# A change to a kernel

A Trainium2 kernel in Tile for eight cores. Each change is traced through the code before it is run; then its result is given, and at the end why.

## The inputs

From the reference program:

~~~python
D_MODEL = 1024
BATCH = 1
SEQ = 1024
DEPTH = 1
PLE_DIM = 256
HG_HEADS = 4
HG_DK = 128
HG_DV = 128
HG_KW = HG_HEADS * HG_DK
HG_VW = HG_HEADS * HG_DV
HG_CHUNK = 64
FOX_HEADS = 8
FOX_DH = 64
FOX_W = FOX_HEADS * FOX_DH
FOX_BLOCK = 128
D_FF = ((-(-8 * D_MODEL // 3) + 255) // 256) * 256
EPS = 1e-6
OFF_HG_Q = 0
OFF_HG_F = OFF_HG_Q + HG_KW
OFF_HG_I = OFF_HG_F + HG_KW
OFF_HG_G = OFF_HG_I + HG_VW
OFF_FOX_Q = OFF_HG_G + HG_VW
OFF_FOX_K = OFF_FOX_Q + FOX_W
OFF_FOX_V = OFF_FOX_K + FOX_W
OFF_FOX_F = OFF_FOX_V + FOX_W
OFF_GATE = OFF_FOX_F + FOX_HEADS
IN_COLS = OFF_GATE + 2 * D_MODEL
kernel_name = "hgrn2_fox_gated_hybrid"
_drawn_inputs = setup_float32
def setup_float32(seed: int = 0) -> dict:
    key = jax.random.key(0)
    ks = jax.random.split(key, 24)
    f32 = jnp.float32
    def w(k, shape, fan_in):
        return jax.random.normal(k, shape, f32) * (fan_in ** -0.5)
    def gain(k, shape):
        return 1.0 + 0.02 * jax.random.normal(k, shape, f32)
    return {
        "x": jax.random.normal(ks[0], (BATCH, SEQ, D_MODEL), f32),
        "p": jax.random.normal(ks[1], (DEPTH, BATCH, SEQ, PLE_DIM), f32),
        "norm_mix_g": gain(ks[2], (DEPTH, D_MODEL)),
        "w_in": w(ks[3], (DEPTH, D_MODEL, IN_COLS), D_MODEL),
        "hg_lb_logits": 0.1 * jax.random.normal(ks[4], (DEPTH + 1, HG_KW), f32),
        "hg_onorm_g": gain(ks[5], (DEPTH, HG_DV)),
        "fox_f_bias": jax.random.uniform(ks[6], (DEPTH, FOX_HEADS), f32, minval=1.0, maxval=4.0),
        "fox_q_norm_g": gain(ks[7], (DEPTH, FOX_DH)),
        "fox_k_norm_g": gain(ks[8], (DEPTH, FOX_DH)),
        "w_branch_a": w(ks[9], (DEPTH, HG_VW, D_MODEL), HG_VW),
        "w_branch_b": w(ks[10], (DEPTH, FOX_W, D_MODEL), FOX_W),
        "w_out": w(ks[11], (DEPTH, D_MODEL, D_MODEL), D_MODEL),
        "norm_ffn_g": gain(ks[12], (DEPTH, D_MODEL)),
        "w_ffn_gate": w(ks[13], (DEPTH, D_MODEL, D_FF), D_MODEL),
        "w_ffn_up": w(ks[14], (DEPTH, D_MODEL, D_FF), D_MODEL),
        "w_ffn_down": w(ks[15], (DEPTH, D_FF, D_MODEL), D_FF),
        "norm_ple_g": gain(ks[16], (DEPTH, D_MODEL)),
        "w_ple_gate": w(ks[17], (DEPTH, D_MODEL, D_MODEL), D_MODEL),
        "w_ple_proj": w(ks[18], (DEPTH, PLE_DIM, D_MODEL), PLE_DIM),
    }
def setup_float32(seed=0):
    import zlib
    import numpy as np
    out = dict(_drawn_inputs(seed))
    spreads = {}
    factors = {'norm_mix_g': 5.052,
     'hg_lb_logits': 8.0,
     'hg_onorm_g': 7.57,
     'fox_q_norm_g': 8.0,
     'fox_k_norm_g': 8.0,
     'norm_ffn_g': 14.751,
     'norm_ple_g': 200.0,
     'w_ple_gate': 22.848,
     'p': 8.0,
     'w_ple_proj': 8.0}
    for name, (base, spread) in spreads.items():
        noise = np.random.default_rng([zlib.crc32(name.encode()), seed]).standard_normal(out[name].shape)
        drawn = base * np.exp(spread * noise) if base else spread * noise
        out[name] = __import__('jax').numpy.asarray(drawn.astype(out[name].dtype))
    for name, factor in factors.items():
        out[name] = (out[name] * factor).astype(out[name].dtype)
    return out
def setup_inputs():
    return {k: jnp.asarray(v).astype(jnp.bfloat16) for k, v in setup_float32(0).items()}
~~~

## The kernel

This version passes the check below.

~~~python
import numpy as np
import ml_dtypes
import concourse.bass as bass
import concourse.tile as tile
from concourse import mybir
BF = mybir.dt.bfloat16
FH = mybir.dt.float16
F32 = mybir.dt.float32
U8 = mybir.dt.uint8
AF = mybir.ActivationFunctionType
ALU = mybir.AluOpType
AX = mybir.AxisListType
EPS = 1e-6
def input_shard_spec():
    return {}
def _tables():
    i = np.arange(128)
    s, t = i[:, None], i[None, :]
    neg = -1e30
    idn = np.eye(128, dtype=np.float32)
    mask_n = np.where(t > s, neg, 0.0)
    mask_t = np.where(t < s, neg, 0.0)
    bfc = np.concatenate([idn, mask_n, mask_t], 1).astype(ml_dtypes.bfloat16)
    fhc = idn.astype(np.float16)
    tri = (s <= t).astype(np.float32)
    f32c = np.concatenate([tri, np.ones((128, 128), np.float32)], 1)
    m8 = (s // 16 == t // 16) & (s % 16 < 8) & (t % 16 >= 8)
    d8 = (s // 8 == t // 8) & (s <= t)
    u8c = np.concatenate([m8, d8], 1).astype(np.uint8)
    half = (np.arange(8) >= 4).astype(np.float32).reshape(1, 8)
    return bfc, fhc, f32c, u8c, half
def kernel(tc, ins, outs):
    nc = tc.nc
    V, S, P, T = nc.vector, nc.scalar, nc.gpsimd, nc.tensor
    pid = nc.partition_id()
    half = pid // 4
    oth = ((pid + 4) % 8) // 4
    head = pid % 4
    out = outs[0]
    D = bass.ds
    x = ins["x"][0]
    w_in = ins["w_in"][0]
    bfc_d, fhc_d, f32c_d, u8c_d, half_d = [nc.inline_tensor(a, name=n) for a, n in zip(_tables(), ["c_bf", "c_fh", "c_f32", "c_u8", "c_half"])]
    from contextlib import ExitStack
    st = ExitStack()
    with st:
        const = st.enter_context(tc.tile_pool(name="const", bufs=1))
        ring = st.enter_context(tc.tile_pool(name="ring", bufs=10))
        ps = st.enter_context(tc.tile_pool(name="ps", bufs=1, space=bass.MemoryType.PSUM))
        mix = ExitStack()
        mx = mix.enter_context(tc.tile_pool(name="mix", bufs=1, side="right"))
        early = ExitStack()
        ea = early.enter_context(tc.tile_pool(name="early", bufs=1))
        def psm():
            return ps.tile([128, 512], F32, name="m", tag="m", bufs=6)
        def pst(dt=FH):
            return ps.tile([128, 8, 128], dt, name="t", tag="t", bufs=2)
        bfc = const.tile([128, 384], BF, name="bfc")
        fhc = const.tile([128, 128], FH, name="fhc")
        f32c = const.tile([128, 256], F32, name="f32c")
        u8c = const.tile([128, 256], U8, name="u8c")
        halfc = const.tile([128, 1], F32, name="halfc")
        gainr = const.tile([26, 128], BF, name="gainr")
        gain = const.tile([128, 26], F32, name="gain")
        xo = const.tile([128, 1024], BF, name="xo")
        po = const.tile([128, 256], BF, name="po")
        fqg = const.tile([128, 64], BF, name="fqg")
        fkg = const.tile([128, 64], BF, name="fkg")
        gg = const.tile([128, 64], F32, name="gg")
        fb = const.tile([128, 1], BF, name="fb")
        ong = const.tile([128, 128], BF, name="ong")
        idb, idh = bfc[:, 0:128], fhc[:, :]
        nhalf = const.tile([128, 8], F32, name="nhalf")
        zc = const.tile([128, 1], F32, name="zc")
        V.memset(nhalf[:], -0.5)
        V.memset(zc[:], 0.0)
        wraw = ea.tile([128, 8, 706], BF, name="wraw")
        wv = w_in.rearrange("(k p) c -> p k c", p=128)
        V.memset(wraw[:, :, 321:322], 0.0)
        xs = [ea.tile([128, 1024], BF, name="xt", tag="xt", bufs=8) for _ in range(8)]
        def load_x(i):
            base = (half if i < 4 else oth) * 512 + (i % 4) * 128
            nc.sync.dma_start(out=xs[i][:], in_=x[D(base, 128), :])
        def load_w(eng, o, src, n):
            eng.dma_start(out=wraw[:, :, o : o + n], in_=wv[:, :, D(src, n)])
        sp = nc.sync
        S.dma_start(out=bfc[:], in_=bfc_d[:, :])
        load_x(0)
        S.dma_start(out=gainr[0:8, :], in_=ins["norm_mix_g"][0].rearrange("(k p) -> k p", p=128))
        S.dma_start(out=gainr[24:26, :], in_=ins["hg_lb_logits"][:, D(head * 128, 128)])
        load_w(sp, 0, 2048 + pid * 64, 64)
        load_w(sp, 64, 2560 + pid * 64, 64)
        load_w(sp, 128, 3072 + pid * 64, 64)
        load_w(sp, 192, 1024 + head * 128, 128)
        load_w(sp, 320, 3584 + pid, 1)
        load_w(sp, 322, 1536 + head * 128, 128)
        sp.dma_start(out=fqg[:], in_=ins["fox_q_norm_g"][0:1, :].to_broadcast([128, 64]))
        sp.dma_start(out=fkg[:], in_=ins["fox_k_norm_g"][0:1, :].to_broadcast([128, 64]))
        sp.dma_start(out=fb[:], in_=ins["fox_f_bias"][0:1, D(pid, 1)].to_broadcast([128, 1]))
        load_x(1)
        load_x(2)
        load_x(3)
        for n, k in enumerate(["norm_ffn_g", "norm_ple_g"]):
            sp.dma_start(out=gainr[8 * n + 8 : 8 * n + 16, :], in_=ins[k][0].rearrange("(k p) -> k p", p=128))
        load_w(sp, 578, 512 + head * 128, 128)
        load_w(sp, 450, head * 128, 128)
        load_x(4)
        load_x(5)
        sp.dma_start(out=ong[:], in_=ins["hg_onorm_g"][0:1, :].to_broadcast([128, 128]))
        load_x(6)
        load_x(7)
        pay_a = const.tile([128, 8, 128], FH, name="pay_a")
        pay_b = const.tile([128, 8, 64], FH, name="pay_b")
        rcv_a = const.tile([128, 8, 128], FH, name="rcv_a")
        rcv_b = const.tile([128, 8, 64], FH, name="rcv_b")
        sga = const.tile([128, 2048], FH, name="sga")
        pp = const.tile([128, 1024], FH, name="pp")
        hg = const.tile([128, 8, 128], FH, name="hg")
        def wtile(pieces, pool=None):
            t = (pool or ring).tile([128, 8, 512], BF, name="w", tag="w")
            for dst, src in pieces(t):
                nc.sync.dma_start(out=dst, in_=src)
            return t
        kp = lambda ap: ap.rearrange("(k p) c -> p k c", p=128)
        def w_gu(n, pool=None):
            return wtile(lambda t: [(t[:, :, 0:256], kp(ins["w_ffn_gate"][0][:, n * 256 : n * 256 + 256])), (t[:, :, 256:512], kp(ins["w_ffn_up"][0][:, n * 256 : n * 256 + 256]))], pool)
        def w_dn(n, pool=None):
            m = 4 if n < 5 else 2
            return wtile(lambda t: [(t[:].rearrange("p (k a) c -> p k (a c)", a=2)[:, 0:m, :], kp(ins["w_ffn_down"][0][n * 512 : n * 512 + m * 128, :]))], pool)
        def w_gate(n):
            return wtile(lambda t: [(t[:], kp(w_in[:, 3592 + n * 512 : 4104 + n * 512]))])
        wgate = [w_gate(0), w_gate(1)]
        sp.dma_start(out=halfc[:], in_=half_d[0:1, D(pid, 1)].to_broadcast([128, 1]))
        sp.dma_start(out=f32c[:], in_=f32c_d[:, :])
        sp.dma_start(out=u8c[:], in_=u8c_d[:, :])
        sp.dma_start(out=po[:], in_=ins["p"][0][0][D(pid * 128, 128), :])
        wgate += [w_gate(2), w_gate(3)]
        wpp = wtile(lambda t: [(t[:].rearrange("p a b -> p (a b)")[:, 0:2048].rearrange("p (k c) -> p k c", k=2), kp(ins["w_ple_proj"][0]))])
        sp.dma_start(out=xo[:], in_=x[D(pid * 128, 128), :])
        wbr = [wtile(lambda t, n=n: [(t[:].rearrange("p (k a) c -> p k (a c)", a=2), kp(ins[n][0]))]) for n in ("w_branch_a", "w_branch_b")]
        wout = [wtile(lambda t, n=n: [(t[:], kp(ins["w_out"][0][:, n * 512 : n * 512 + 512]))]) for n in range(2)]
        wgu, wdn = {}, {}
        wgu[0] = w_gu(0)
        V.tensor_copy(fhc[:], bfc[:, 0:128])
        gps = pst(BF)
        T.transpose(gps[:, 0, 0:8], gainr[0:8, :], bfc[0:8, 0:8])
        V.tensor_copy(gain[:, 0:8], gps[:, 0, 0:8])
        wsc = mx.tile([128, 8, 706], FH, name="wsc")
        def scale_w(a, b):
            for k in range(8):
                V.tensor_scalar(wsc[:, k, a:b], wraw[:, k, a:b], gain[:, k : k + 1], None, ALU.mult)
        hT = mx.tile([128, 8, 1024], FH, name="hT")
        qx = mx.tile([128, 8, 64], FH, name="qx")
        kx = mx.tile([128, 8, 64], FH, name="kx")
        vv = mx.tile([128, 8, 192], FH, name="vv")
        vf = mx.tile([128, 8, 65], FH, name="vf")
        gs = mx.tile([128, 4, 128], FH, name="gs")
        lgl = mx.tile([128, 8], F32, name="lgl")
        qT = mx.tile([67, 1024], FH, name="qT")
        kT = mx.tile([67, 1024], FH, name="kT")
        ss = mx.tile([128, 8], F32, name="ss")
        rs = mx.tile([128, 8], F32, name="rs")
        rq = mx.tile([128, 8, 2], F32, name="rq")
        def stat(i):
            S.activation(pp[:], xs[i][:], AF.Square, scale=1.0 / 32, accum_out=ss[:, i : i + 1])
            P.tensor_scalar(rs[:, i : i + 1], ss[:, i : i + 1], EPS, None, ALU.add)
            P.tensor_tensor(out=rs[:, i : i + 1], in0=rs[:, i : i + 1], in1=nhalf[:, 0:1], op=ALU.pow)
        def norm(i):
            xn = ea.tile([128, 1024], FH, name="xn", tag="xn", bufs=2)
            V.tensor_scalar(xn[:], xs[i][:], rs[:, i : i + 1], None, ALU.mult)
            tp = pst()
            for k in range(8):
                T.transpose(tp[:, k, :], xn[:, k * 128 : (k + 1) * 128], idh)
            sl = hT[:, :, i * 128 : (i + 1) * 128]
            if i % 2:
                S.copy(sl, tp[:])
            else:
                V.tensor_copy(sl, tp[:])
        def proj(i):
            pa = psm()
            n = 450 if i < 4 else 321
            for k in range(8):
                T.matmul(pa[:, 0:n], hT[:, k, i * 128 : (i + 1) * 128], wsc[:, k, 0:n], start=(k == 0), stop=(k == 7))
            for h in range(2):
                j2 = mx.tile([128, 64], FH, name="j2", tag="j2", bufs=2)
                S.activation(j2[:], pa[:, h * 64 : h * 64 + 64], AF.Square, scale=0.125, accum_out=rq[:, i, h : h + 1])
            P.tensor_scalar(rq[:, i, :], rq[:, i, :], EPS, None, ALU.add)
            P.tensor_tensor(out=rq[:, i, :], in0=rq[:, i, :], in1=nhalf[:, 0:2], op=ALU.pow)
            S.copy(vv[:, i, :], pa[:, 128:320])
            if i < 4:
                S.activation(gs[:, i, :], pa[:, 322:450], AF.Sigmoid)
            V.tensor_scalar(lgl[:, i : i + 1], pa[:, 320:321], fb[:], None, ALU.add)
            V.scalar_tensor_tensor(qx[:, i, :], pa[:, 0:64], rq[:, i, 0:1], gg[:], ALU.mult, ALU.mult)
            V.tensor_scalar(kx[:, i, :], pa[:, 64:128], rq[:, i, 1:2], None, ALU.mult)
            if i < 4:
                V.tensor_tensor(out=gs[:, i, :], in0=gs[:, i, :], in1=pa[:, 322:450], op=ALU.mult)
        def fox_t(lh):
            o = half if lh == 0 else oth
            tp = pst()
            for i in range(4):
                T.transpose(tp[0:64, i, :], qx[:, lh * 4 + i, :], idh)
                T.transpose(tp[0:64, 4 + i, :], kx[:, lh * 4 + i, :], idh)
            V.tensor_copy(qT[0:64, D(o * 512, 512)].rearrange("p (i t) -> p i t", i=4), tp[0:64, 0:4, :])
            V.tensor_copy(kT[0:64, D(o * 512, 512)].rearrange("p (i t) -> p i t", i=4), tp[0:64, 4:8, :])
            V.tensor_copy(vf[:, D(o * 4, 4), 0:64], vv[:, lh * 4 : lh * 4 + 4, 0:64])
        lb = const.tile([128, 2], F32, name="lb")
        ldif = const.tile([128, 1], F32, name="ldif")
        noml = const.tile([128, 1], F32, name="noml")
        for i in range(2):
            stat(i)
        norm(0)
        scale_w(0, 192)
        scale_w(192, 450)
        V.tensor_tensor(out=gg[:], in0=fqg[:], in1=fkg[:], op=ALU.mult)
        V.tensor_scalar(gg[:], gg[:], 0.125, None, ALU.mult)
        norm(1)
        proj(0)
        stat(2)
        stat(3)
        norm(2)
        proj(1)
        norm(3)
        stat(4)
        proj(2)
        scale_w(578, 706)
        scale_w(450, 578)
        gps = pst(BF)
        T.transpose(gps[:, 0, 0:26], gainr[:], bfc[0:26, 0:26])
        V.tensor_copy(gain[:, 8:26], gps[:, 0, 8:26])
        V.tensor_tensor(out=ldif[:], in0=gain[:, 24:25], in1=gain[:, 25:26], op=ALU.subtract)
        S.activation(lb[:, 0:1], ldif[:], AF.Sigmoid)
        S.activation(lb[:, 1:2], ldif[:], AF.Sigmoid, scale=-1.0)
        V.tensor_scalar(noml[:], lb[:, 1:2], -1.0, None, ALU.mult)
        proj(3)
        stat(5)
        Bo = mx.tile([128, 513], F32, name="Bo")
        B2 = mx.tile([128, 513], F32, name="B2")
        ko = mx.tile([128, 512], FH, name="ko")
        ke = mx.tile([128, 512], FH, name="ke")
        sg = mx.tile([128, 512], F32, name="sg")
        sq = mx.tile([128, 512], FH, name="sq")
        qs = mx.tile([128, 512], FH, name="qs")
        qe = mx.tile([128, 512], FH, name="qe")
        k2 = mx.tile([128, 512], FH, name="k2")
        dec = mx.tile([128, 4], F32, name="dec")
        kn = mx.tile([128, 4, 128], FH, name="kn")
        kn2 = mx.tile([128, 3, 128], FH, name="kn2")
        kv = mx.tile([128, 384], F32, name="kv")
        Ss = [mx.tile([128, 128], F32, name="S%d" % j) for j in range(4)]
        Sb = [mx.tile([128, 128], BF, name="Sb%d" % j) for j in range(4)]
        X = {w: mx.tile([128, 512], FH, name="X%d" % w) for w in (64, 32, 16, 8)}
        qd = mx.tile([128, 512], BF, name="qd")
        kd = mx.tile([128, 512], BF, name="kd")
        zt = mx.tile([128, 128], FH, name="zt")
        V.memset(zt[:], 0.0)
        V.memset(Bo[:, 0:1], 0.0)
        V.memset(vf[:, :, 64:65], 1.0)
        V.memset(qT[64:67, :], 1.0)
        V.memset(qT[64:65, :], 0.0)
        def dtile():
            return mx.tile([128, 512], F32, name="d", tag="d", bufs=2)
        def win(ap, w):
            return ap.rearrange("p (n w) -> p n w", w=w)
        Bt = Bo[:, 1:513]
        def diff(eng, w, first):
            d = dtile()
            eng.tensor_tensor(out=win(d[:], w), in0=win(Bt, w), in1=Bo[:, first:513:w].unsqueeze(2).to_broadcast([128, 512 // w, w]) if first else Bo[:, 0:512:w].unsqueeze(2).to_broadcast([128, 512 // w, w]), op=ALU.subtract)
            return d
        def H_in():
            pf = psm()
            for k in range(8):
                T.matmul(pf[:], wsc[:, k, 578:706], hT[:, k, 0:512], start=(k == 0), stop=(k == 7))
            S.activation(sg[:], pf[:], AF.Sigmoid)
            pq = psm()
            for k in range(8):
                T.matmul(pq[:], wsc[:, k, 450:578], hT[:, k, 0:512], start=(k == 0), stop=(k == 7))
            S.activation(sq[:], pq[:], AF.Sigmoid)
            V.tensor_tensor(out=qs[:], in0=sq[:], in1=pq[:], op=ALU.mult)
            V.tensor_scalar(ko[:], sg[:], noml[:], lb[:, 1:2], ALU.mult, ALU.add)
            P.tensor_tensor(out=gs[:], in0=gs[:], in1=ong[:].unsqueeze(1).to_broadcast([128, 4, 128]), op=ALU.mult)
            V.tensor_tensor(out=hg[:], in0=hT[:, :, D(head * 128, 128)], in1=gain[:, 0:8].unsqueeze(2).to_broadcast([128, 8, 128]), op=ALU.mult)
        def H_scan():
            tc.keep_in_program_order(S.preload_act_table_set("natural_log_exp_and_others"))
            tc.keep_in_program_order(S.activation(Bo[:, 1:513], sg[:], AF.Ln, scale=lb[:, 1:2], bias=lb[:, 0:1]))
            V.tensor_tensor_scan(Bo[:, 1:513], Bo[:, 1:513], zc[:].to_broadcast([128, 512]), 0.0, ALU.add, ALU.add)
        def H_inter():
            d = diff(P, 128, 0)
            S.activation(qe[:], d[:], AF.Exp)
            V.tensor_tensor(out=qe[:], in0=qe[:], in1=qs[:], op=ALU.mult)
            d = diff(V, 128, 128)
            S.activation(k2[:, 0:384], d[:, 0:384], AF.Exp, scale=-1.0)
            V.tensor_tensor(out=k2[:, 0:384], in0=k2[:, 0:384], in1=ko[:, 0:384], op=ALU.mult)
            V.tensor_tensor(out=dec[:], in0=Bo[:, 128:513:128], in1=Bo[:, 0:512:128], op=ALU.subtract)
            S.activation(dec[:], dec[:], AF.Exp)
        def H_kv():
            tp = pst()
            for j in range(3):
                T.transpose(tp[:, j, :], k2[:, j * 128 : (j + 1) * 128], idh)
            S.copy(kn2[:], tp[:, 0:3, :])
            skv = psm()
            for j in range(3):
                T.matmul(skv[:, j * 128 : (j + 1) * 128], kn2[:, j, :], vv[:, j, 64:192], start=True, stop=True)
            S.copy(kv[:], skv[:, 0:384])
        def H_level(w, eng):
            d = diff(eng, 2 * w, w)
            e3 = win(X[w][:], 2 * w)
            S.activation(e3[:, :, 0:w], win(d[:], 2 * w)[:, :, 0:w], AF.Exp, scale=-1.0)
            S.activation(e3[:, :, w : 2 * w], win(d[:], 2 * w)[:, :, w : 2 * w], AF.Exp)
            V.tensor_tensor(out=e3[:, :, 0:w], in0=e3[:, :, 0:w], in1=win(ko[:], 2 * w)[:, :, 0:w], op=ALU.mult)
            V.tensor_tensor(out=e3[:, :, w : 2 * w], in0=e3[:, :, w : 2 * w], in1=win(qs[:], 2 * w)[:, :, w : 2 * w], op=ALU.mult)
        def H_diag():
            d = diff(V, 8, 4)
            V.tensor_scalar(d[:], d[:], 80.0, -80.0, ALU.min, ALU.max)
            S.activation(qd[:], d[:], AF.Exp)
            S.activation(kd[:], d[:], AF.Exp, scale=-1.0)
            V.tensor_tensor(out=qd[:], in0=qd[:], in1=qs[:], op=ALU.mult)
            V.tensor_tensor(out=kd[:], in0=kd[:], in1=ko[:], op=ALU.mult)
        def gate(n):
            pz = psm()
            for k in range(8):
                T.matmul(pz[:], hg[:, k, :], wgate[n][:, k, :], start=(k == 0), stop=(k == 7))
            (S.copy if n % 2 else V.tensor_copy)(sga[:, n * 512 : n * 512 + 512], pz[:])
        poT = const.tile([128, 2, 128], BF, name="poT")
        def p_proj():
            tp = pst(BF)
            for k in range(2):
                T.transpose(tp[:, k, :], po[:, k * 128 : k * 128 + 128], idb)
            V.tensor_copy(poT[:], tp[:, 0:2, :])
            wppv = wpp[:].rearrange("p a b -> p (a b)")
            for n in range(2):
                pz = psm()
                for k in range(2):
                    T.matmul(pz[:], poT[:, k, :], wppv[:, k * 1024 + n * 512 : k * 1024 + n * 512 + 512], start=(k == 0), stop=(k == 1))
                V.tensor_scalar(pp[:, n * 512 : n * 512 + 512], pz[:], 0.5, None, ALU.mult)
        H_in()
        norm(4)
        stat(6)
        fox_t(0)
        norm(5)
        proj(4)
        stat(7)
        H_scan()
        gate(0)
        norm(6)
        proj(5)
        H_inter()
        norm(7)
        proj(6)
        gate(1)
        H_level(64, P)
        H_kv()
        proj(7)
        early.close()
        ringb = st.enter_context(tc.tile_pool(name="ringb", bufs=3, reuse_waits="tile"))
        lt = mix.enter_context(tc.tile_pool(name="late", bufs=1, side="right", reuse_waits="tile"))
        wgu[1] = w_gu(1)
        wdn[0] = w_dn(0)
        wgu[2] = w_gu(2, ringb)
        wgu[3] = w_gu(3, ringb)
        wdn[1] = w_dn(1, ringb)
        wgu[4] = w_gu(4)
        wgu[5] = w_gu(5)
        wdn[2] = w_dn(2)
        def H_other_a():
            pf = psm()
            for k in range(8):
                T.matmul(pf[:], wsc[:, k, 578:706], hT[:, k, 512:1024], start=(k == 0), stop=(k == 7))
            e2 = lt.tile([128, 512], F32, name="e2")
            S.activation(e2[:], pf[:], AF.Abs)
            S.activation(e2[:], e2[:], AF.Exp, scale=-1.0)
            S.activation(e2[:], e2[:], AF.Ln, bias=1.0)
            V.scalar_tensor_tensor(e2[:], pf[:], 0.0, e2[:], ALU.min, ALU.subtract)
            S.activation(e2[:], e2[:], AF.Exp)
            S.activation(B2[:, 0:512], e2[:], AF.Ln, scale=lb[:, 1:2], bias=lb[:, 0:1])
            V.tensor_scalar(ke[:], e2[:], noml[:], lb[:, 1:2], ALU.mult, ALU.add)
            V.tensor_tensor_scan(B2[:, 0:512], B2[:, 0:512], zc[:].to_broadcast([128, 512]), 0.0, ALU.add, ALU.add)
        def H_other_b():
            e2 = lt.tile([128, 512], FH, name="e2b")
            S.activation(e2[:], B2[:, 0:512], AF.Exp, scale=-1.0, bias=B2[:, 511:512])
            V.tensor_tensor(out=ke[:], in0=ke[:], in1=e2[:], op=ALU.mult)
            tp = pst()
            for j in range(4):
                T.transpose(tp[:, j, :], ke[:, j * 128 : (j + 1) * 128], idh)
            S.copy(kn[:], tp[:, 0:4, :])
            sp = psm()
            for j in range(4):
                T.matmul(sp[:, 0:128], kn[:, j, :], vv[:, 4 + j, 64:192], start=(j == 0), stop=(j == 3))
            V.tensor_scalar(Ss[0][:], sp[:, 0:128], halfc[:], None, ALU.mult)
            P.tensor_copy(Sb[0][:], Ss[0][:])
            for j in range(3):
                V.scalar_tensor_tensor(Ss[j + 1][:], Ss[j][:], dec[:, j : j + 1], kv[:, j * 128 : (j + 1) * 128], ALU.mult, ALU.add)
                P.tensor_copy(Sb[j + 1][:], Ss[j + 1][:])
        sc = lt.tile([128, 512], FH, name="sc")
        def H_scores():
            pA, pB, pC = psm(), psm(), psm()
            T.matmul(pA[:], zt[:], qs[:], start=True, stop=False, skip_group_check=True)
            for j in range(4):
                for w in (64, 32, 16):
                    for i in range(64 // w):
                        a = 2 * w * i
                        kk = j * 128 + a
                        T.matmul(pA[a : a + w, kk + w : kk + 2 * w], X[w][:, kk : kk + w], X[w][:, kk + w : kk + 2 * w], start=False, stop=True, skip_group_check=True)
            for j in range(4):
                c = slice(j * 128, (j + 1) * 128)
                T.matmul(pB[:, c], X[8][:, c], X[8][:, c], start=True, stop=True)
                T.matmul(pC[:, c], kd[:, c], qd[:, c], start=True, stop=True)
            S.copy(sc[:], pA[:])
            v4 = lambda ap: ap.rearrange("p (j t) -> p j t", j=4)
            V.copy_predicated(v4(sc[:]), u8c[:, 0:128].unsqueeze(1).to_broadcast([128, 4, 128]), v4(pB[:]))
            V.copy_predicated(v4(sc[:]), u8c[:, 128:256].unsqueeze(1).to_broadcast([128, 4, 128]), v4(pC[:]))
        ya = lt.tile([128, 512], FH, name="ya")
        def H_out():
            po_ = psm()
            for j in range(4):
                c = slice(j * 128, (j + 1) * 128)
                T.matmul(po_[:, c], sc[:, c], vv[:, j, 64:192], start=True, stop=False)
                T.matmul(po_[:, c], qe[:, c], Sb[j][:], start=False, stop=True)
            sso = lt.tile([128, 4], F32, name="sso")
            for j in range(4):
                junk = lt.tile([128, 128], FH, name="junk", tag="junk", bufs=2)
                S.activation(junk[:, 0:128], po_[:, j * 128 : (j + 1) * 128], AF.Square, scale=128 ** -0.5, accum_out=sso[:, j : j + 1])
            P.tensor_scalar(sso[:], sso[:], EPS, None, ALU.add)
            P.tensor_tensor(out=sso[:], in0=sso[:], in1=nhalf[:, 0:4], op=ALU.pow)
            for j in range(4):
                c = slice(j * 128, (j + 1) * 128)
                V.scalar_tensor_tensor(ya[:, c], po_[:, c], sso[:, j : j + 1], gs[:, j, :], ALU.mult, ALU.mult)
            tp = pst()
            for j in range(4):
                T.transpose(tp[:, j, :], ya[:, j * 128 : (j + 1) * 128], idh)
            V.tensor_copy(pay_a[:, D(half * 4, 4), :], tp[:, 0:4, :])
        kx3 = lt.tile([128, 8, 3], FH, name="kx3")
        P.memset(kx3[:, :, 0:1], 1.0)
        def F_c():
            lg = lt.tile([128, 8], F32, name="lg")
            la = lt.tile([128, 8], F32, name="la")
            le = lt.tile([128, 8], F32, name="le")
            V.tensor_copy(lg[:, D(half * 4, 4)], lgl[:, 0:4])
            V.tensor_copy(lg[:, D(oth * 4, 4)], lgl[:, 4:8])
            V.tensor_scalar(la[:], lg[:], -1.0, None, ALU.mult)
            V.tensor_tensor(out=la[:], in0=la[:], in1=lg[:], op=ALU.max)
            S.activation(la[:], la[:], AF.Exp, scale=-1.0)
            S.activation(la[:], la[:], AF.Ln, bias=1.0)
            V.tensor_scalar(lg[:], lg[:], 0.0, None, ALU.min)
            V.tensor_tensor(out=lg[:], in0=lg[:], in1=la[:], op=ALU.subtract)
            V.memset(le[:, 0:1], 0.0)
            V.tensor_tensor_scan(le[:, 1:8], lg[:, 0:7], zc[:].to_broadcast([128, 7]), 0.0, ALU.add, ALU.add)
            pc = psm()
            T.matmul(pc[:, 0:8], f32c[:, 0:128], lg[:], start=True, stop=False)
            T.matmul(pc[:, 0:8], f32c[:, 128:256], le[:], start=False, stop=True)
            ncs = lt.tile([128, 8], F32, name="ncs")
            V.tensor_scalar(ncs[:], pc[:, 0:8], -1.0, None, ALU.mult)
            V.tensor_copy(kx3[:, :, 1], ncs[:])
            V.tensor_tensor(out=kx3[:, :, 2], in0=ncs[:], in1=kx3[:, :, 1], op=ALU.subtract)
            tp = pst()
            for i in range(8):
                T.transpose(tp[64:67, i, :], kx3[:, i, :], idh)
            V.tensor_copy(kT[64:67, :].rearrange("p (i t) -> p i t", i=8), tp[64:67])
        mm = lt.tile([128, 8, 2], F32, name="mm")
        nm = lt.tile([128, 8], FH, name="nm")
        def F_max(i):
            n = (i + 1) * 128
            nt = (n + 511) // 512
            for b in range(nt):
                c0, c1 = b * 512, min(n, b * 512 + 512)
                sp_ = psm()
                last = b == nt - 1
                T.matmul(sp_[:, 0 : c1 - c0], qT[:, i * 128 : n], kT[:, c0:c1], start=True, stop=not last)
                if last:
                    T.matmul(sp_[:, c1 - c0 - 128 : c1 - c0], idb, bfc[:, 128:256], start=False, stop=True)
                V.reduce_max(mm[:, i, b : b + 1], sp_[:, 0 : c1 - c0], AX.X)
        def F_mrow(h):
            s4 = slice(h * 4, h * 4 + 4)
            if h:
                V.tensor_tensor(out=mm[:, s4, 0], in0=mm[:, s4, 0], in1=mm[:, s4, 1], op=ALU.max)
            V.tensor_scalar(nm[:, s4], mm[:, s4, 0], -1.0, None, ALU.mult)
            tp = pst()
            for i in range(4):
                T.transpose(tp[64:65, i, :], nm[:, h * 4 + i : h * 4 + i + 1], idh)
            V.tensor_copy(qT[64:65, h * 512 : h * 512 + 512].rearrange("p (i t) -> p i t", i=4), tp[64:65, 0:4, :])
        pT = [lt.tile([128, 1024 - 128 * j], FH, name="pT%d" % j) for j in range(8)]
        def F_exp(h, j):
            t0, t1 = max(j * 128, h * 512), h * 512 + 512
            sp_ = psm()
            dg = t0 == j * 128
            T.matmul(sp_[:, 0 : t1 - t0], kT[:, j * 128 : j * 128 + 128], qT[:, t0:t1], start=True, stop=not dg)
            if dg:
                T.matmul(sp_[:, 0:128], idb, bfc[:, 256:384], start=False, stop=True)
            S.activation(pT[j][:, t0 - j * 128 : t1 - j * 128], sp_[:, 0 : t1 - t0], AF.Exp)
        def F_pv(i):
            ov = psm()
            for j in range(i + 1):
                T.matmul(ov[:, 0:65], pT[j][:, (i - j) * 128 : (i - j + 1) * 128], vf[:, j, :], start=(j == 0), stop=(j == i))
            rd = lt.tile([128, 1], F32, name="rd", tag="rd", bufs=3)
            V.reciprocal(rd[:], ov[:, 64:65])
            V.tensor_scalar(pay_b[:, i, :], ov[:, 0:64], rd[:], None, ALU.mult)
        xch = tc.collective(replica_groups=[list(range(8))], shared_outs=[rcv_a[:], rcv_b[:]], sems=2)
        cc = xch.__enter__()
        P.memset(pay_a[:], 0.0)
        H_other_a()
        gate(2)
        fox_t(1)
        F_c()
        H_level(32, V)
        gate(3)
        p_proj()
        for i in range(4):
            F_max(i)
        F_mrow(0)
        H_level(16, P)
        H_other_b()
        for i in range(4, 8):
            F_max(i)
        for j in range(4):
            F_exp(0, j)
        H_level(8, V)
        H_diag()
        F_mrow(1)
        H_scores()
        for j in range(8):
            F_exp(1, j)
        H_out()
        cc.remote_dma_broadcast_einops(rcv_a[:], pay_a[:], remote_sem=cc.sems[0], rearrange="R p S f -> S p R f")
        for i in range(8):
            F_pv(i)
        cc.remote_dma_broadcast_einops(rcv_b[:], pay_b[:], remote_sem=cc.sems[1], rearrange="R p S f -> S p R f")
        cc.wait_inc(cc.sems[0], 16, acquire=[rcv_a[:]])
        cc.wait_inc(cc.sems[1], 16, acquire=[rcv_b[:]])
        xch.__exit__(None, None, None)
        S.activation(sga[:], sga[:], AF.Tanh, scale=0.5)
        mix.close()
        dn = st.enter_context(tc.tile_pool(name="dense", bufs=1, side="right", reuse_waits="tile"))
        ring2 = st.enter_context(tc.tile_pool(name="ring2", bufs=4, side="right", reuse_waits="tile"))
        wgu[6] = w_gu(6, ring2)
        wgu[7] = w_gu(7, ring2)
        wdn[3] = w_dn(3, ring2)
        wgu[8] = w_gu(8, ring2)
        wgu[9] = w_gu(9)
        wdn[4] = w_dn(4)
        wgu[10] = w_gu(10)
        wdn[5] = w_dn(5)
        wple = [wtile(lambda t, n=n: [(t[:], kp(ins["w_ple_gate"][0][:, n * 512 : n * 512 + 512]))]) for n in range(2)]
        yT = dn.tile([128, 8, 128], FH, name="yT")
        yb = dn.tile([128, 8, 64], FH, name="yb")
        def get_a():
            V.tensor_copy(yT[:, 0:4, :], rcv_a[:, D(half * 4, 4), :])
        def get_b():
            V.tensor_copy(yb[:], rcv_b[:])
            tp = pst()
            for a in range(4):
                T.transpose(tp[:, a, :], yb[:, 2 * a : 2 * a + 2, :].rearrange("p h d -> p (h d)"), idh)
            V.tensor_copy(yT[:, 4:8, :], tp[:, 0:4, :])
        mg = dn.tile([128, 1024], FH, name="mg")
        tt = {}
        for b in range(2):
            (get_b if b else get_a)()
            for n in range(2):
                c = slice(n * 512, n * 512 + 512)
                wb = wbr[b][:].rearrange("p (k a) c -> p k (a c)", a=2)
                pu = psm()
                for k in range(4):
                    T.matmul(pu[:], yT[:, 4 * b + k, :], wb[:, k, c], start=(k == 0), stop=(k == 3))
                t = dn.tile([128, 512], F32, name="mt", tag="mt", bufs=4)
                V.scalar_tensor_tensor(t[:], sga[:, b * 1024 + n * 512 : b * 1024 + n * 512 + 512], 1.0, pu[:], ALU.add, ALU.mult)
                if b:
                    V.tensor_tensor(out=mg[:, c], in0=tt[n][:], in1=t[:], op=ALU.add)
                tt[n] = t
        def transposed(src, name, g0=None):
            dt = FH if g0 is None else BF
            o = dn.tile([128, 8, 128], dt, name=name)
            for hh in range(2):
                tp = pst()
                s4 = slice(hh * 4, hh * 4 + 4)
                for k in range(4):
                    T.transpose(tp[:, k, :], src[:, (hh * 4 + k) * 128 : (hh * 4 + k + 1) * 128], idh)
                if g0 is None:
                    (V.tensor_copy if hh == 0 else S.copy)(o[:, s4, :], tp[:, 0:4, :])
                else:
                    V.tensor_tensor(out=o[:, s4, :], in0=tp[:, 0:4, :], in1=gain[:, g0 + hh * 4 : g0 + hh * 4 + 4].unsqueeze(2).to_broadcast([128, 4, 128]), op=ALU.mult)
            return o
        def rstd_of(xf, name):
            s_ = dn.tile([128, 2], F32, name=name)
            r_ = dn.tile([128, 1], F32, name=name + "r")
            j_ = dn.tile([128, 512], FH, name="junk2", tag="junk2", bufs=1)
            for n in range(2):
                S.activation(j_[:], xf[:, n * 512 : n * 512 + 512], AF.Square, scale=1.0 / 32, accum_out=s_[:, n : n + 1])
            P.tensor_scalar(r_[:], s_[:, 0:1], s_[:, 1:2], EPS, ALU.add, ALU.add)
            P.tensor_tensor(out=r_[:], in0=r_[:], in1=nhalf[:, 0:1], op=ALU.pow)
            return r_
        mgT = transposed(mg, "mgT")
        x1 = dn.tile([128, 1024], FH, name="x1")
        for n in range(2):
            c = slice(n * 512, n * 512 + 512)
            pz = psm()
            for k in range(8):
                T.matmul(pz[:], mgT[:, k, :], wout[n][:, k, :], start=(k == 0), stop=(k == 7))
            V.scalar_tensor_tensor(x1[:, c], pz[:], 0.5, xo[:, c], ALU.mult, ALU.add)
        r1 = rstd_of(x1, "r1")
        hfT = transposed(x1, "hfT", 8)
        hid = dn.tile([128, 2816], BF, name="hid")
        hidT = dn.tile([128, 22, 128], BF, name="hidT")
        pd = [psm(), psm()]
        def down(m):
            wv_ = wdn[m][:].rearrange("p (k a) c -> p k (a c)", a=2)
            for k in range(m * 4, min(22, m * 4 + 4)):
                for n in range(2):
                    T.matmul(pd[n][:], hidT[:, k, :], wv_[:, k % 4, n * 512 : n * 512 + 512], start=(k == 0), stop=(k == 21))
        def hid_t(n):
            tp = pst(BF)
            for q in range(2):
                T.transpose(tp[:, q, :], hid[:, n * 256 + q * 128 : n * 256 + q * 128 + 128], idb)
            V.tensor_copy(hidT[:, 2 * n : 2 * n + 2, :], tp[:, 0:2, :])
        for n in range(11):
            pz = psm()
            for k in range(8):
                T.matmul(pz[:], hfT[:, k, :], wgu[n][:, k, :], start=(k == 0), stop=(k == 7))
            sl = dn.tile([128, 256], F32, name="sl", tag="sl", bufs=3)
            S.activation(sl[:], pz[:, 0:256], AF.Silu, scale=r1[:])
            V.scalar_tensor_tensor(hid[:, n * 256 : n * 256 + 256], pz[:, 256:512], r1[:], sl[:], ALU.mult, ALU.mult)
            if n:
                hid_t(n - 1)
            if n >= 3 and n % 2:
                down((n - 3) // 2)
        hid_t(10)
        down(4)
        down(5)
        x2 = dn.tile([128, 1024], FH, name="x2")
        for n in range(2):
            c = slice(n * 512, n * 512 + 512)
            V.tensor_tensor(out=x2[:, c], in0=pd[n][:], in1=x1[:, c], op=ALU.add)
        r2 = rstd_of(x2, "r2")
        hpT = transposed(x2, "hpT", 16)
        P.tensor_scalar(r2[:], r2[:], 0.5, None, ALU.mult)
        oo = [dn.tile([128, 512], BF, name="oo%d" % n) for n in range(2)]
        og = [ring.tile([128, 8, 512], BF, name="w", tag="w") for n in range(2)]
        with tc.collective(replica_groups=[list(range(8))], shared_outs=[og[0][:], og[1][:]], sems=2) as cc:
            for n in range(2):
                c = slice(n * 512, n * 512 + 512)
                pz = psm()
                for k in range(8):
                    T.matmul(pz[:], hpT[:, k, :], wple[n][:, k, :], start=(k == 0), stop=(k == 7))
                sl = dn.tile([128, 512], FH, name="sl2", tag="sl2", bufs=2)
                S.activation(sl[:], pz[:], AF.Tanh, scale=r2[:])
                V.scalar_tensor_tensor(sl[:], sl[:], 1.0, pp[:, c], ALU.add, ALU.mult)
                V.tensor_tensor(out=oo[n][:], in0=sl[:], in1=x2[:, c], op=ALU.add)
                cc.remote_dma_broadcast_einops(og[n][:], oo[n][:], remote_sem=cc.sems[n], repeat="R p f -> S p R f")
            for n in range(2):
                cc.wait_inc(cc.sems[n], 16, acquire=[og[n][:]])
        for n in range(2):
            (nc.sync if n == 0 else S).dma_start(out=out[0].rearrange("(r p) f -> p r f", p=128)[:, :, n * 512 : n * 512 + 512], in_=og[n][:])
~~~

## The check

Each version is built for the chip and then run in the instruction-level simulator with its race detector on. The run must end, and the outputs must be finite and agree with the reference within bounds. A version can fail by a data race, a semaphore race, a deadlock, NaN or inf, wrong values, a read of memory that it has not written, or a refusal by the build. The simulator fills memory that was never written with NaN and refuses most reads of bytes that still belong to an earlier tile. Tile gives a tile its slot at its first write; tiles of one tag take their slots in the order in which the code first writes them, while other ready work may be reordered; a deadlock over slots is found when the kernel is built. The race detector takes semaphore waits and drains, with what follows from them, as order. Queue order serves between TensorE's matmuls and transposes, except in the row-tile case below; on another engine it does not order a compute instruction's write after an earlier compute instruction's read, whatever the distance. It also counts as data races, when nothing orders them, two engines on one PSUM bank and 32-partition quadrant, reads included; two matmuls from different row tiles of one tiling mode into one bank and quadrant; and two Pool instructions in which different Q7 cores both read or both write the same 16 partitions, the cores being counted from each operand's start partition. A wait on an engine's compute instruction covers its earlier compute instructions. Most reads of SBUF or PSUM bytes last written under another tensor's name are refused, padding included.

## Change 1, to the kernel above

~~~diff
--- before.py
+++ after.py
@@ -3,6 +3,7 @@
 import concourse.bass as bass
 import concourse.tile as tile
 from concourse import mybir
+from concourse.replica_groups import PhysicalAddress, get_dma_mask_from_physical, logical_to_physical_core_id
 BF = mybir.dt.bfloat16
 FH = mybir.dt.float16
 F32 = mybir.dt.float32
@@ -630,6 +631,12 @@
         r2 = rstd_of(x2, "r2")
         hpT = transposed(x2, "hpT", 16)
         P.tensor_scalar(r2[:], r2[:], 0.5, None, ALU.mult)
+        def eight(mask):
+            out_mask = 0
+            while out_mask.bit_count() < 8:
+                out_mask |= mask & -mask
+                mask &= mask - 1
+            return out_mask
         oo = [dn.tile([128, 512], BF, name="oo%d" % n) for n in range(2)]
         og = [ring.tile([128, 8, 512], BF, name="w", tag="w") for n in range(2)]
         with tc.collective(replica_groups=[list(range(8))], shared_outs=[og[0][:], og[1][:]], sems=2) as cc:
@@ -642,8 +649,14 @@
                 S.activation(sl[:], pz[:], AF.Tanh, scale=r2[:])
                 V.scalar_tensor_tensor(sl[:], sl[:], 1.0, pp[:, c], ALU.add, ALU.mult)
                 V.tensor_tensor(out=oo[n][:], in0=sl[:], in1=x2[:, c], op=ALU.add)
-                cc.remote_dma_broadcast_einops(og[n][:], oo[n][:], remote_sem=cc.sems[n], repeat="R p f -> S p R f")
-            for n in range(2):
-                cc.wait_inc(cc.sems[n], 16, acquire=[og[n][:]])
+            for arm in tc.SwitchCoreId([mybir.EngineType.Pool]):
+                rank = arm.logical % 8
+                to = PhysicalAddress.from_phys(logical_to_physical_core_id(arm.logical - rank, arm.node_id_4), node_id=arm.node_id_4)
+                mask = eight(get_dma_mask_from_physical(arm.pa.phys, to.phys))
+                for n in range(2):
+                    cc.remote_dma(og[n][:, rank, :], oo[n][:], remote_sem=cc.sems[n], pid=to.pnc, routing_id=to.rid, dma_engine_mask=mask)
+                if rank == 0:
+                    for n in range(2):
+                        cc.wait_inc(cc.sems[n], 64, acquire=[og[n][:]])
         for n in range(2):
             (nc.sync if n == 0 else S).dma_start(out=out[0].rearrange("(r p) f -> p r f", p=128)[:, :, n * 512 : n * 512 + 512], in_=og[n][:])
~~~

### Trace

1. The diff, in order.
 - Import hunk: three names from `concourse.replica_groups`. No device memory.
 - `eight(mask)`: a host helper that builds a bit mask. No device memory.
 - Removed: `cc.remote_dma_broadcast_einops(og[n][:], oo[n][:], ...)` for n = 0, 1, and the unconditional `cc.wait_inc(cc.sems[n], 16, acquire=[og[n][:]])` for both n.
 - Added: a Pool `tc.SwitchCoreId` with one arm per core. Each arm sends `oo[n]` to `og[n][:, rank, :]` on core `to`; only the arm `rank == 0` has `wait_inc(..., 64, ...)`. Touched: `oo0`, `oo1`, two `og` tiles of ring tag "w", `cc.sems[0]` and `cc.sems[1]`.
 - The last loop, which stores `og[n][:]` to `out`, is context and is unchanged.

2. `eight`. For a mask of sixteen ones, trip 1 takes bit 0 and leaves bits 1 to 15; trip 8 takes bit 7; the count is 8 and the loop ends. Does it end for a mask with fewer than eight ones? Then `mask` reaches 0, `mask & -mask` is 0, and the count never grows. What `get_dma_mask_from_physical` returns is not printed, so this stays undecided and carries little weight.

3. The destination. `rank = arm.logical % 8`, and `to` is built from `arm.logical - rank`. For logical 0: rank 0, target 0. For logical 3: rank 3, target 0. For logical 7: rank 7, target 0. Every arm therefore names the group's first core. `to` never names core 1 to 7 as a destination.

4. Shapes. `og[n]` is [128, 8, 512] BF; `og[n][:, rank, :]` is [128, 512] BF. `oo[n]` is [128, 512] BF. Both sides hold 1024 bytes per partition, with the same dtype, so no cast is asked for. Rank 0 fills bytes 0 to 1023 of the row, rank 3 fills 3072 to 4095, rank 7 fills 7168 to 8191. The eight pieces are disjoint and cover 8192 bytes. Can two senders collide on core 0? No, the `rank` index separates them.

5. The source. `V.tensor_tensor(out=oo[n][:], ...)` writes `oo[n]` before the sends in code order, and both sends read it under its own name. Tile tracks that write-to-read dependency and places the semaphore; the move of send 0 behind the arithmetic for n = 1 only delays it. `oo0` and `oo1` are separate tiles, so the second half does not overwrite the first. This closes.

6. The count 64 against the old 16. In the old form 16 per semaphore from eight senders is 2 per sender, which fits sixteen engines shared over eight destinations. In the new form each sender uses eight engines for its one destination. The Trainium skill's DMA page says that a DMA's completion semaphore counts its participating engines, each posting a strongly ordered +1 after its data. It describes local DMAs, but carried over to this mask, 8 senders × 8 engines = 64. Semaphore 0 receives the n = 0 sends and semaphore 1 the n = 1 sends. Can a wait for 64 pass before one piece has landed? Only 64 increments exist per semaphore, so all are needed. On core 0 the count and the data close.

7. The effect on core 0. Its arm waits on both semaphores and acquires `og[0][:]` and `og[1][:]`. The stores on `nc.sync` and `S` follow on other engines and read `og[n]`; Tile makes a read wait on the tracked acquire. Core 0 stores eight complete rank pieces. No race is visible there.

8. Cores 1 to 7: who writes their `og[n]`? Under the old broadcast with `repeat="R p f -> S p R f"`, each core's piece went to all eight cores, so core 5 received eight pieces of `og[0]` and eight of `og[1]`. With the new code, by step 3, no remote write has core 5 as target. No local instruction writes `og` either: `og[n][:, rank, :]` in the arm of core 5 is an address on core 0. So core 5's `og[0]` and `og[1]` receive zero bytes under that name.

9. Do cores 1 to 7 read them? The final lines are outside the `SwitchCoreId` and outside any `if rank == 0`:
 `for n in range(2): (nc.sync if n == 0 else S).dma_start(out=out[0]..., in_=og[n][:])`.
 They run on all eight cores. On core 5, n = 0 reads 128 × 8192 bytes of `og[0]`, and n = 1 the same of `og[1]`.

10. What stands in those bytes? `og` comes from `ring.tile([128, 8, 512], BF, name="w", tag="w")`, a ring of 10 slots. Ring requests before it: `wgate` 4, `wpp` 1, `wbr` 2, `wout` 2, `wgu[0]` 1 make 10; then `wgu[1]`, `wdn[0]`, `wgu[4]`, `wgu[5]`, `wdn[2]`, `wgu[9]`, `wdn[4]`, `wgu[10]`, `wdn[5]` and two `wple` make 21. The two `og` are the 22nd and 23rd, so their slots have held weight tiles, for instance those of `wgu[1]` and `wdn[0]` if slots turn over in order. On cores 1 to 7 the bytes were last written under a weight tile's name.

11. Could the acquire count as the writer there? `cc.wait_inc(..., acquire=[og[n][:]])` is now printed only under `if rank == 0:`. Core 5's arm has no acquire. `shared_outs=[og[0][:], og[1][:]]` announces the buffers for peers to write; nothing printed shows it filling them. So the read on core 5 finds bytes of an earlier tile, which the check refuses.

12. Could something earlier stop the run? Cores 1 to 7 issue no wait on `cc.sems`, so none hangs there; core 0 receives its 64. Neither remaining collective semaphore is read early. The senders' release of `oo` is the builder's matter, and nothing reuses `oo` after it. Whether the builder objects to an acquire in only one arm is left out of the printed lines.

13. Weighing. The certain fault is the unguarded `in_=og[n][:]` on cores 1 to 7, on every schedule, since those buffers have no writer. Even if the read were allowed, the stored result on those cores would be old weights. A build loop in `eight` or a builder refusal is only possible. An escape exists only if cores other than rank 0 are not held to this read. The forecast is a refused read of another tile's bytes.

Verdict before the run: it reads memory that it has not written, or goes out of bounds (chance of passing: 13 in 100).

### Result

The version read memory that it had not written, or went out of bounds.

~~~text
concourse.bass_interp.WorkerFailure: Worker process crashed during simulation: 2 (exit code 1), 3 (exit code 1), 4 (exit code 1), 5 (exit code 1), 7 (exit code 1), 8 (exit code 1)
Worker 2 raised RuntimeError: Attempt to read data for sbuf tensor w_1474 (id: 207) accessed memory that's potentially conflicting with
- w_672 (line 121, id: 121)
(The other workers' errors are in this exception's `raised`, and on stderr.)
~~~

## Trying a fix

Steps 8 to 11 found this fault. Worker 2's message fits the unguarded store: `w_1474` (id 207) is likely an `og` tile of tag "w", and `w_672` (id 121) the earlier tile in its bytes. The store belongs in the `rank == 0` arm.

~~~diff
--- before.py
+++ after.py
@@ -659,4 +659,4 @@
                     for n in range(2):
                         cc.wait_inc(cc.sems[n], 64, acquire=[og[n][:]])
-        for n in range(2):
-            (nc.sync if n == 0 else S).dma_start(out=out[0].rearrange("(r p) f -> p r f", p=128)[:, :, n * 512 : n * 512 + 512], in_=og[n][:])
+                    for n in range(2):
+                        P.dma_start(out=out[0].rearrange("(r p) f -> p r f", p=128)[:, :, n * 512 : n * 512 + 512], in_=og[n][:])
~~~

Only core 0, which receives all eight pieces, still reads `og`; inside its arm each store waits for 64. Pool issues the stores because the switch names only Pool. Both sends precede them, so no wait should block a send. The main risk is that cores 1 to 7 now leave `out` unwritten, which passes only if the result is taken from core 0. A smaller one is a plain DMA inside the collective's arm. Chance of passing: 76 in 100.

The patched version passed the check.

The pass confirms that the check accepts no store to `out` from cores 1 to 7 and a plain DMA inside the collective's arm; the patched version was not run on a chip. The patch cures the fault: the seven cores no longer read `og`, and the gather onto core 0 stays. It gives up the split of the two stores over `nc.sync` and `S`, since Pool now issues both.

## Why change 1 failed

The rule that decides the case is the check's: most reads of SBUF or PSUM bytes last written under another tensor's name are refused. No count helps against it: a store after the join waits for the largest total over the arms, and the join pads the others up to it, which brings no data.

Before the change, the `repeat=` broadcast pushed each piece to all eight cores, so every core had its buffers filled before its stores read them.

On a chip the seven cores would store stale weights into `out`. Whether that spoils the result depends on whether their `out` counts or is shared, which is not printed, so harm is unclear.

The trace in hindsight. Steps 8 to 11 decided it.

Step 7, "Its arm waits on both semaphores", is false: `wait_inc` only declares the count; the later stores wait for 64.

Step 12, "Cores 1 to 7 issue no wait on `cc.sems`", is false for the dependents: their stores after the join also wait for 64, padded by the join.

Step 10's 21 requests recount correctly, but its example "`wgu[1]` and `wdn[0]`" does not: in strict rotation requests 22 and 23 follow 12 and 13, `wdn[0]` and `wgu[4]`.

The result settles the doubts of steps 2 and 12: the kernel built, so `eight` ended and the one-arm acquire was accepted. Step 6 carried a local-DMA rule over to remote sends; its 64 agrees with the patched version's pass.

To carry over. When a broadcast to all cores becomes a gather onto one core, check every later read of the receive buffer for a guard that confines it to the receiving core, or for another write that fills the buffer on the other cores. A declared or padded semaphore count does not put data into the buffer on the others.
